# A change to a kernel

A Trainium2 kernel in raw Bass. Each change is traced through the code before it is run; then its result is given, and at the end why.

## The inputs

From the reference program:

~~~python
D_MODEL = 1024
BATCH = 1
SEQ = 2048
DEPTH = 1
CHUNK = 64
MIX_WIDTH = D_MODEL
ATTN_WIDTH = MIX_WIDTH // 2
SGU_WIDTH = MIX_WIDTH - ATTN_WIDTH
HEAD_DIM = 64
N_HEADS = ATTN_WIDTH // HEAD_DIM
KV_HEADS = 2
GQA_GROUP = N_HEADS // KV_HEADS
WINDOW = 128
WINDOW_CHUNKS = WINDOW // CHUNK
ROPE_THETA = 10000.0
SGU_BLOCK = 128
SGU_GROUPS = 4
SGU_GROUP_DIM = SGU_WIDTH // SGU_GROUPS
Q_DIM = N_HEADS * HEAD_DIM
KV_DIM = KV_HEADS * HEAD_DIM
IN_DIM = Q_DIM + 2 * KV_DIM + 2 * SGU_WIDTH
D_FF = int(math.ceil((8 * D_MODEL / 3) / 256) * 256)
NORM_EPS = 1e-6
NEG_INF = -1e30
kernel_name = "hymba_swa_sink_gmlp_sandwich_block"
_drawn_inputs = setup_inputs
def setup_inputs(seed: int = 0) -> dict:
    key = jax.random.key(seed)
    ks = jax.random.split(key, 18)
    f32 = jnp.float32
    def gain(k, n):
        return 1.0 + 0.05 * jax.random.normal(k, (DEPTH, n), f32)
    return {
        "x": jax.random.normal(ks[0], (BATCH, SEQ, D_MODEL), f32),
        "norm_mix_pre": gain(ks[1], D_MODEL),
        "norm_mix_post": gain(ks[2], D_MODEL),
        "w_in": jax.random.normal(ks[3], (DEPTH, D_MODEL, IN_DIM), f32) * D_MODEL ** -0.5,
        "attn_sinks": 0.5 * jax.random.normal(ks[4], (DEPTH, N_HEADS), f32),
        "sgu_ln_g": gain(ks[5], SGU_WIDTH),
        "sgu_ln_b": 0.02 * jax.random.normal(ks[6], (DEPTH, SGU_WIDTH), f32),
        "sgu_w": jax.random.normal(ks[7], (DEPTH, SGU_GROUPS, SGU_BLOCK, SGU_BLOCK), f32) * SGU_BLOCK ** -0.5,
        "sgu_b": 1.0 + 0.1 * jax.random.normal(ks[8], (DEPTH, SGU_GROUPS, SGU_BLOCK), f32),
        "norm_out_attn": gain(ks[9], ATTN_WIDTH),
        "norm_out_sgu": gain(ks[10], SGU_WIDTH),
        "w_out": jax.random.normal(ks[11], (DEPTH, MIX_WIDTH, D_MODEL), f32) * MIX_WIDTH ** -0.5,
        "norm_ffn_pre": gain(ks[12], D_MODEL),
        "norm_ffn_post": gain(ks[13], D_MODEL),
        "w_gate": jax.random.normal(ks[14], (DEPTH, D_MODEL, D_FF), f32) * D_MODEL ** -0.5,
        "w_up": jax.random.normal(ks[15], (DEPTH, D_MODEL, D_FF), f32) * D_MODEL ** -0.5,
        "w_down": jax.random.normal(ks[16], (DEPTH, D_FF, D_MODEL), f32) * D_FF ** -0.5,
    }
def setup_inputs(seed=0):
    import zlib
    import numpy as np
    out = dict(_drawn_inputs(seed))
    spreads = {}
    factors = {'attn_sinks': 8.0, 'sgu_ln_g': 3.015, 'sgu_ln_b': 7.019}
    for name, (base, spread) in spreads.items():
        noise = np.random.default_rng([zlib.crc32(name.encode()), seed]).standard_normal(out[name].shape)
        drawn = base * np.exp(spread * noise) if base else spread * noise
        out[name] = __import__('jax').numpy.asarray(drawn.astype(out[name].dtype))
    for name, factor in factors.items():
        out[name] = (out[name] * factor).astype(out[name].dtype)
    return out
~~~

## The kernel

This version passes the check below. Parts that the changes do not touch are left out, as marked.

~~~python
import numpy as np
import concourse.bass as bass
from concourse import mybir
F32 = mybir.dt.float32
F32R = mybir.dt.float32r
BF16 = mybir.dt.bfloat16
ALU = mybir.AluOpType
ACT = mybir.ActivationFunctionType
AX_X = mybir.AxisListType.X
P = 128
SEQ, D = 2048, 1024
KD = D // P
TILES = SEQ // P
HD, NH, KVH = 64, 8, 2
PAIRS = NH // KVH
AW = NH * HD
SW = 512
SG = SW // P
CH = 64
QKV = AW + 2 * KVH * HD
WIN = QKV + 2 * SW
DFF = 2816
BLK = 1024
NB = SEQ // BLK
BT = BLK // P
BP = BT // 2
GW = 256
NG = DFF // GW
GROUPS = NB * NG
HK = KD // 2
Q = HK * P
ZQ = QKV // 2
NP = TILES // 2
NQ = NP - 1
A11, A12, A22, L1, L2, L3, L4 = range(7)
B12, B22, B11, B21, R3, R1, R2, R4 = range(8)
UP_PRODUCTS = [(A11, B11), (L1, R1), (L2, R2), (L3, R3), (A12, B21), (L4, B22), (A22, R4)]
DOWN_PRODUCTS = [A11, L2, L3, A22, L1, L4, A12]
EPS = 1e-6
NEG = -1e30
def build_kernel(nc, x, x_q, w_uv, w_qkv, w_out, w_gu, w_dn, gain_in, gain_out, post_mix, pre_ffn,
                 post_ffn, sinks, ln_g, ln_b, sgu_wt, sgu_bt, rope, out):
    mix_d = nc.dram_tensor("mix_d", (SEQ, D), F32).ap()
    hl_d = nc.dram_tensor("hl_d", (NP, P, 2, 7, Q), F32).ap()
    x1_d = nc.dram_tensor("x1_d", (SEQ, D), F32).ap()
    h2_d = nc.dram_tensor("h2_d", (NB, P, BP, 7, Q), F32).ap()
    act_d = nc.dram_tensor("act_d", (NB, P, 7, BP, NG, P), F32).ap()
    KB = 1024
    START = 1152
    def at(name, kb, shape, dt=F32):
        return nc.alloc_sbuf_tensor_at(name, [P] + list(shape), dt, offset=START + int(kb * KB))
    w_at = [168 - 16 * i for i in range(7)]
    wu_raw = [at(f"wu_raw{i}", kb + 8, [HK, SW]) for i, kb in enumerate(w_at)]
    wu_lo = [at(f"wu_lo{i}", kb + 8, [HK, SW], F32R) for i, kb in enumerate(w_at)]
    wu_hi = [at(f"wu_hi{i}", kb, [HK, SW], F32R) for i, kb in enumerate(w_at)]
    lb_raw = [at(f"lb_raw{i}", 30 * i, [8, Q]) for i in range(2)]
    lb_lo = [at(f"lb_lo{i}", 30 * i, [8, Q], F32R) for i in range(2)]
    lb_hi = [at(f"lb_hi{i}", 30 * i + 16, [7, Q], F32R) for i in range(2)]
    xs = [at(f"xs{i}", 60 + 4 * i, [D]) for i in range(2)]
    lng, lnb = at("lng", 68, [SW]), at("lnb", 70, [SW])
    bp1, bp5, bu2, bu3 = (at(n, 184 + 2 * i, [SW]) for i, n in enumerate(("bp1", "bp5", "bu2", "bu3")))
    bv12, bv21, bv22 = (at(n, 192 + 2 * i, [SW]) for i, n in enumerate(("bv12", "bv21", "bv22")))
    gu = [at(f"gu{i}", 198 + 2 * i, [SW]) for i in range(2)]
    tn = [at(f"tn{i}", 202 + 2 * i, [SW]) for i in range(2)]
    vn = [at(f"vn{i}", 206 + 2 * i, [SW]) for i in range(2)]
# ... lines 66 to 72 stand in the diff
    wq_in = {q: at(f"wq_in{q}", kb, [HK, ZQ]) for q, kb in ((B22, 8), (B21, 0), (B12, 60), (B11, 22))}
    wq_r1, wq_r2 = at("wq_r1", 16, [HK, ZQ]), at("wq_r2", 22, [HK, ZQ])
    xa_raw = [at(f"xa_raw{i}", w_at[5 + i] + 12, [2, Q]) for i in range(2)]
    aO = at("aO", 0, [AW])
    cs = at("cs", 60, [TILES, 96])
    mixA = [at(f"mixA{i}", 66 + 2 * i, [AW]) for i in range(2)]
    squaresA = at("squaresA", 70, [AW], BF16)
    ap1, ap5, au2, au3 = (at(n, 184 + 1.5 * i, [ZQ]) for i, n in enumerate(("ap1", "ap5", "au2", "au3")))
    ropeA, ropeB = at("ropeA", 190, [AW + P]), at("ropeB", 192.5, [AW + P])
    krot = at("krot", 195, [P])
    z = [at(f"z{i}", 196 + 3 * i, [QKV]) for i in range(2)]
    qrot, qT = at("qrot", 202, [AW]), at("qT", 204, [AW])
    kA = [at(f"kA{i}", 206 + 0.5 * i, [P]) for i in range(2)]
    kB = at("kB", 207, [P])
    vA = [at(f"vA{i}", 207.5 + 0.5 * i, [P]) for i in range(3)]
    vB = [at(f"vB{i}", 209 + 0.5 * i, [P]) for i in range(2)]
    probs = at("probs", 210, [NH * P])
    probsT = at("probsT", 214, [NH * P])
    raw_at = [116, 116, 116, 100, 84, 116, 100, 84]
    wo_hi_at = [180, 148, 168, 176, 156, 136, 144, 124]
    wo_lo_at = [164, 132, 172, 152, 160, 140, 120, 128]
    wout_raw = [at(f"wout_raw{c}", kb, [D]) for c, kb in enumerate(raw_at)]
    wout_hi = [at(f"wout_hi{c}", kb, [D], F32R) for c, kb in enumerate(wo_hi_at)]
    wout_lo = [at(f"wout_lo{c}", kb, [D], F32R) for c, kb in enumerate(wo_lo_at)]
    mixT_hi = [at(f"mixT_hi{i}", 32 + 4 * i, [D], F32R) for i in range(2)]
    mixT_lo = [at(f"mixT_lo{i}", 40 + 4 * i, [D], F32R) for i in range(2)]
    mixin = [at(f"mixin{i}", 48 + 4 * i, [D]) for i in range(2)]
    xres = [at(f"xres{i}", 56 + 4 * i, [D]) for i in range(2)]
    ytmp = at("ytmp", 112, [D])
    quarters = at("quarters", 202, [8, Q])
    postm = at("postm", 188, [D])
    pref = at("pref", 184, [D])
    h2n = at("h2n", 116, [D])
    squares2 = at("squares2", 200, [D], BF16)
    s_at = [0, 16, 64, 168, 152, 120, 136]
    s_raw = [at(f"s_raw{i}", kb + 8, [BP, Q]) for i, kb in enumerate(s_at)]
    s_hi = [at(f"s_hi{i}", kb, [BP, Q], F32R) for i, kb in enumerate(s_at)]
    s_lo = [at(f"s_lo{i}", kb + 8, [BP, Q], F32R) for i, kb in enumerate(s_at)]
    t_at = [80, 32]
    t_raw = [at(f"t_raw{u}", kb, [8, Q]) for u, kb in enumerate(t_at)]
    t_lo = [at(f"t_lo{u}", kb, [8, Q], F32R) for u, kb in enumerate(t_at)]
    t_hi = [at(f"t_hi{u}", kb + 16, [7, Q], F32R) for u, kb in enumerate(t_at)]
    th = [at(f"th{i}", 184 + 2 * i, [512]) for i in range(2)]
    v12, v21, u2, u3, p1, p5, v22 = (at(n, 188 + 2 * i, [512]) for i, n in enumerate(("v12", "v21", "u2", "u3", "p1", "p5", "v22")))
    ac = at("ac", 202, [8, 512])
    sil = at("sil", 110, [4, 512])
    tb_hi_at, tb_lo_at = [0, 22], [80, 44]
    tb_raw = [at(f"tb_raw{i}", kb, [NG, 512]) for i, kb in enumerate(tb_lo_at)]
    tb_sub = [at(f"tb_sub{i}", kb, [NG, 512]) for i, kb in enumerate(tb_hi_at)]
    tb_hi = [at(f"tb_hi{i}", kb, [NG, 512], F32R) for i, kb in enumerate(tb_hi_at)]
    tb_lo = [at(f"tb_lo{i}", kb, [NG, 512], F32R) for i, kb in enumerate(tb_lo_at)]
    sb_raw = [at(f"sb_raw{i}", kb, [NG, P]) for i, kb in enumerate((102, 130))]
    sb_hi = [at(f"sb_hi{i}", kb, [NG, P], F32R) for i, kb in enumerate((66, 119))]
    sb_lo = [at(f"sb_lo{i}", kb + 5.5, [NG, P], F32R) for i, kb in enumerate((66, 119))]
    y = at("y", 144, [TILES, D])
    postf = at("postf", 208, [D])
    squares3 = at("squares3", 212, [D], BF16)
    x1r = [at(f"x1r{i}", 110 + 4 * i, [D]) for i in range(2)]
    place = [218.0]
    def small(name, *shape):
        t = at(name, place[0], shape)
        place[0] += (4 * int(np.prod(shape)) + 31) // 32 * 32 / KB
        return t
    ident = small("ident", P)
# ... lines 137 to 174 left out
    w_sum, w_hi_done, w_split = sem("w_sum"), sem("w_hi_done"), sem("w_split")
# ... lines 176 to 209 left out
    tb_in, tb_sub_in = [sem(f"tb_in{i}") for i in range(4)], pair("tb_sub_in")
    tb_sum, tb_hi_done, tb_split = sem("tb_sum"), sem("tb_hi_done"), sem("tb_split")
    sb_in = pair("sb_in")
    sb_hi_done, sb_split = sem("sb_hi_done"), sem("sb_split")
    dn_done, y_added = sem("dn_done"), sem("y_added")
    ssf_done, msf_ready, rstdf_ready = sem("ssf_done"), sem("msf_ready"), sem("rstdf_ready")
    ssl_done, tail_done = sem("ssl_done"), sem("tail_done")
    yf_done, out_done, x1r_in, out_stored = sem("yf_done"), sem("out_done"), pair("x1r_in"), sem("out_stored")
    def rows(t):
        return bass.ds(t * P, P)
    def flat(ap):
        return ap.rearrange("p a n -> p (a n)")
    def chunk(c):
        return slice(c * P, (c + 1) * P)
    def final_tile(f):
        return 2 * f + 1 if f < TILES // 2 else 2 * f - TILES
    def add_x1(e, f):
        t = final_tile(f)
        e.wait_ge(x1r_in[f % 2], 16 * (f // 2 + 1))
        e.wait_ge(yf_done, f + 1)
        e.tensor_tensor(y[:, t, :], y[:, t, :], x1r[f % 2][:, :], ALU.add).then_inc(out_done, 1)
    def over_groups(e, body):
        for b in range(NB):
            body(b * NG, b, True, False)
            with e.Fori(1, NG - 1) as g:
                body(b * NG + g, b, False, False)
            body(b * NG + NG - 1, b, False, True)
    block = nc.Block()
    with block:
        @block.sync
        def _(e):
            e.dma_start(gq[:, :], gain_in).then_inc(gains_in, 16)
            def load_xq(j):
                if j >= 2:
                    e.wait_ge(in_done, 7 * (j - 1))
                if j >= 3:
                    e.wait_ge(hl_out, 64 * (j - 2))
                e.dma_start(lb_raw[j % 2][:, 0:4, :], x_q[NP - 1 - j, :, :, :]).then_inc(xq_in[j % 2], 16)
            def load_xs(j):
                for par in range(2):
                    if j:
                        e.wait_ge(ssx_done, 2 * j)
                    e.dma_start(xs[par][:, :], x[rows(2 * (NP - 1 - j) + par), :]).then_inc(xs_in[par], 16)
            def store_hl(j, c):
                first, end = ((1, 4), (4, 8))[c]
                e.wait_ge(lsplit, 3 * j + (1, 3)[c])
                e.dma_start(hl_d[NP - 1 - j, :, 0, first - 1:end - 1, :],
                            lb_hi[j % 2][:, first - 1:end - 1, :].bitcast(F32)).then_inc(hl_out, 16)
                e.dma_start(hl_d[NP - 1 - j, :, 1, first - 1:end - 1, :],
                            lb_lo[j % 2][:, first:end, :].bitcast(F32)).then_inc(hl_out, 16)
            def store_mixB(j):
                for i, par in enumerate((1, 0)):
                    e.wait_ge(mix_done, 2 * j + i + 1)
                    e.dma_start(mix_d[rows(2 * (NP - 1 - j) + par), AW:D], sB[par][:, :]).then_inc(mixB_out[par], 16)
            e.dma_start(lb_raw[0][:, 0:2, :], x_q[NP - 1, :, 0:2, :]).then_inc(xq_half, 16)
            e.dma_start(wu_b11[:, 0:2, :], w_uv[2, :, 0:2, :]).then_inc(w_in_loaded[B11], 16)
            e.dma_start(wu_b11[:, 2:4, :], w_uv[2, :, 2:4, :]).then_inc(b11_rest, 16)
            e.dma_start(lb_raw[0][:, 2:4, :], x_q[NP - 1, :, 2:4, :]).then_inc(xq_in[0], 16)
            e.dma_start(wu_b12[:, 0:2, :], w_uv[0, :, 0:2, :]).then_inc(w_in_loaded[B12], 16)
            e.dma_start(wu_b12[:, 2:4, :], w_uv[0, :, 2:4, :]).then_inc(b12_rest, 16)
            for dst, q in ((wu_b22, B22), (wu_b21, B21)):
                e.dma_start(dst[:, :, :], w_uv[q, :, :, :]).then_inc(w_in_loaded[q], 16)
            load_xq(1)
            load_xs(0)
# ... lines 274 to 281 stand in the diff
            load_xs(3)
            for j in range(2, NP - 1):
                load_xq(j + 1)
                if j == 2:
                    store_hl(j, 0)
                    store_hl(j, 1)
                store_mixB(j - 2)
                if j + 2 < NP:
                    load_xs(j + 2)
                if j > 2:
                    store_hl(j, 0)
                    store_hl(j, 1)
            def load_wq(q):
                e.dma_start(wq_in[q][:, :, :], w_qkv[q, :, :, :]).then_inc(w_in_loaded[q], 16)
            e.wait_ge(ssx_done, TILES)
            load_wq(B12)
            e.wait_ge(in_done, 7 * (NP - 2) + 4)
            e.wait_ge(hl_out, 64 * (NP - 2))
            load_wq(B11)
            load_wq(B22)
            e.wait_ge(in_done, 7 * (NP - 2) + 5)
            load_wq(B21)
            store_mixB(NP - 3)
            def load_hl_hi(p):
                b = (p + 1) % 2
                e.dma_start(lb_hi[b][:, :, :].bitcast(F32), hl_d[p, :, 0, :, :]).then_inc(hl_in[b], 16)
            def load_hl_lo(p):
                b = (p + 1) % 2
                e.dma_start(lb_lo[b][:, 1:8, :].bitcast(F32), hl_d[p, :, 1, :, :]).then_inc(hl_in[b], 16)
            def store_mixA(k):
                e.wait_ge(mix_done, TILES + k + 1)
                e.dma_start(mix_d[rows(k), 0:AW], mixA[k % 2][:, :]).then_inc(mixA_out[k % 2], 16)
            def load_mix(k):
                if k < 2:
                    e.wait_ge(in_done, 7 * (2 * NP - 1))
                else:
                    e.wait_ge(mixT_full, 2 * k - 2)
                e.wait_ge(mixA_out[k % 2], 16 * (k // 2 + 1))
                e.wait_ge(mixB_out[k % 2], 16 * NP)
                e.dma_start(mixin[k % 2][:, :], mix_d[rows(k), :]).then_inc(mix_in[k % 2], 16)
            def load_x(k):
                e.dma_start(xres[k % 2][:, :], x[rows(k), :]).then_inc(xres_in[k % 2], 16)
            def load_wout(c):
                if c >= 5:
                    e.wait_ge(wout_split, c - 2)
                elif c in (1, 2):
                    e.wait_ge(wout_split, c)
                e.dma_start(wout_raw[c][:, :], w_out[chunk(c), :]).then_inc(wout_in[c], 16)
            e.wait_ge(w_sum, 4 + 3)
            e.dma_start(cs[:, :, :], rope).then_inc(cs_in, 16)
            e.wait_ge(w_sum, 4 + 4)
            e.wait_ge(w_split, 9 + 3)
            load_hl_hi(1)
            store_mixB(NP - 2)
            e.wait_ge(w_sum, 4 + 4)
            e.wait_ge(w_split, 9 + 6)
            load_hl_lo(1)
            store_mixB(NP - 1)
            for j in range(NP - 1):
                if j + 2 < NP - 1:
                    e.wait_ge(in_done, 7 * (NP + j + 1))
                    load_hl_hi(j + 2)
                    load_hl_lo(j + 2)
                if j == 3:
# ... lines 346 to 510 left out
            for c, half in enumerate((slice(512, D), slice(0, 512))):
# ... lines 512 to 592 left out
                if j:
                    rms_A(2 * j - 1)
                if j + 1 < NP:
                    lower_right(j + 1)
                    rotate(2 * j + 2)
                else:
                    rms_mix(0)
                rms_A(2 * j)
            rms_y(0)
            rms_A(TILES - 1)
            for k in range(1, TILES):
                rms_mix(k)
                rms_y(k)
            e.wait_ge(ssy_done, TILES)
            for f in range(TILES):
                e.wait_ge(msf_ready, f + 1)
                if f >= 2:
                    e.wait_ge(yf_done, f - 1)
                e.tensor_tensor(rstdf[:, f % 2:f % 2 + 1], msf[:, f % 2:f % 2 + 1], mhalf[:, 0:1],
                                ALU.pow).then_inc(rstdf_ready, 1)
                if f < TILES - 1:
                    add_x1(e, f)
        @block.scalar
        def _(e):
            def first_hi(h):
                e.wait_ge((xq_half, xq_in[0])[h], 16)
                quads = slice(2 * h, 2 * h + 2)
                for k in range(HK):
                    ins = e.activation(lb_hi[0][:, quads, chunk(k)], lb_raw[0][:, quads, chunk(k)], ACT.Copy,
                                       scale=gq[:, 8 * h + k:8 * h + k + 1])
                ins.then_inc(lhi_done, 2 - h)
            def scale_xq(j):
                q = lb_raw[j % 2]
                e.wait_ge(xq_in[j % 2], 16 * (j // 2) + 16)
                for kh in range(2):
                    for k in range(HK):
                        quads = q[:, 2 * kh:2 * kh + 2, k * P:(k + 1) * P]
                        ins = e.activation(quads, quads, ACT.Copy, scale=gq[:, 8 * kh + k:8 * kh + k + 1])
                ins.then_inc(xq_scaled, 1)
            def left_hi(j, c):
                b = j % 2
                first, end = ((1, 4), (4, 6), (6, 8))[c]
                if c:
                    e.wait_ge(lsum_done, 4 * (j - 1) + 2 * c)
                else:
                    e.wait_ge(xq_scaled, j)
                if 2 <= j < NP:
                    e.wait_ge(in_done, 7 * (j - 1))
                    if j >= 3:
                        e.wait_ge(hl_out, 64 * (j - 2))
                e.activation(lb_hi[b][:, first - 1:end - 1, :], lb_raw[b][:, first:end, :], ACT.Copy).then_inc(lhi_done, 1)
            def wu_hi_part(slot, src, ks=slice(0, HK)):
                e.activation(wu_hi[slot][:, ks, :], src[:, ks, :], ACT.Copy).then_inc(w_hi_done, 1)
            def stats_x(j):
                if j:
                    e.wait_ge(rstdx_ready, j)
                for par in range(2):
                    e.wait_ge(xs_in[par], 16 * (j + 1))
                    e.activation(squaresx[par][:, :], xs[par][:, :], ACT.Square,
                                 accum_out=ssx[:, par:par + 1]).then_inc(ssx_done, 1)
                e.wait_ge(ssx_done, 2 * j + 2)
                e.activation(msx[:, :], ssx[:, :], ACT.Copy, scale=1.0 / D, bias=EPS).then_inc(msx_ready, 1)
            def uv_copy(j, c):
                e.wait_ge(in_done, 7 * j + c + 1)
# ... lines 657 to 663 stand in the diff
                if j and par:
                    e.wait_ge(rsmix_ready, j)
                e.activation(squaresB[par][:, :], sB[par][:, :], ACT.Square, accum_out=ssB[:, par:par + 1]).then_inc(ssmix_done, 1)
            def mean_B(j):
                e.wait_ge(ssmix_done, 2 * j + 2)
                e.activation(msB[:, :], ssB[:, :], ACT.Copy, scale=1.0 / SW, bias=EPS).then_inc(msmix_ready, 1)
            def mix_B(j):
                e.wait_ge(rsmix_ready, j + 1)
                for par in (1, 0):
                    e.activation(sB[par][:, :], sB[par][:, :], ACT.Copy, scale=rsB[:, par:par + 1]).then_inc(mix_done, 1)
            def gelu_v(j, par):
                r = rstdx[:, 2 * (NP - 1 - j) + par:2 * (NP - 1 - j) + par + 1]
                dst = (bv12, bv22)[par]
                if par:
                    e.wait_ge(rstdx_ready, j + 1)
                if j:
                    e.wait_ge((v12_first, v22_first)[par], j)
                    e.activation(dst[:, :], dst[:, :], ACT.Gelu, scale=r).then_inc(gel_done, 1)
# ... lines 682 to 688 stand in the diff
                if j == 0:
                    e.wait_ge(in_done, 6 + par)
                    src = GU[0][3 * par]
                elif par:
                    e.wait_ge(v21_first, j)
                    src = bv21[:, :]
                else:
                    e.wait_ge(in_done, 7 * j + 5)
                    src = GU[j % 2][0]
                if j:
                    e.wait_ge(sB_done, 2 * j)
                e.activation(gu[par][:, :], src, ACT.Gelu, scale=r).then_inc(gel_done, 1)
            def wq_hi_part(i):
                e.wait_ge(in_done, 7 * (NP - 1) + i + 1)
                t = UP_PRODUCTS[i][1]
                if t < R3:
                    src = wq_in[t]
                    e.wait_ge(w_in_loaded[t], 32 if t != B11 else 32)
                else:
                    src = {R1: wq_r1, R2: wq_r2}[t] if t in (R1, R2) else wq_raw[i]
                    e.wait_ge(w_sum, 4 + {R1: 1, R2: 2, R3: 3, R4: 4}[t])
                e.activation(wq_hi[i][:, :, :], src[:, :, :], ACT.Copy).then_inc(w_hi_done, 1)
            e.wait_ge(gains_in, 16)
            first_hi(0)
            e.wait_ge(w_in_loaded[B11], 16)
            wu_hi_part(0, wu_b11, slice(0, 2))
            e.wait_ge(b11_rest, 16)
            wu_hi_part(0, wu_b11, slice(2, 4))
            first_hi(1)
            e.wait_ge(w_in_loaded[B12], 16)
            e.activation(wu_hi[6][:, 0:2, :], wu_b12[:, 0:2, :], ACT.Copy).then_inc(b12_hi, 1)
            e.wait_ge(b12_rest, 16)
            wu_hi_part(6, wu_b12, slice(2, 4))
            e.wait_ge(w_in_loaded[B22], 16)
            wu_hi_part(5, wu_b22)
            e.wait_ge(w_in_loaded[B21], 16)
            wu_hi_part(4, wu_b21)
            scale_xq(1)
            e.wait_ge(w_sum, 1)
            wu_hi_part(1, wu_raw[1])
# ... lines 729 to 743 stand in the diff
            gelu_u(0, 1)
            uv_copy(1, 1)
            scale_xq(2)
            left_hi(2, 0)
            gelu_v(1, 1)
            stats_x(2)
            left_hi(2, 1)
            left_hi(2, 2)
            gelu_u(1, 0)
            gelu_v(1, 0)
            gelu_u(1, 1)
            squares_B(0, 1)
            squares_B(0, 0)
            mean_B(0)
            for j in range(2, NP):
                ahead = j + 1 < NP
                if j == 2:
                    mix_B(0)
                uv_copy(j, 0)
                if j == 2:
                    scale_xq(j + 1)
                elif ahead:
                    stats_x(j + 1)
                else:
                    wq_hi_part(0)
                uv_copy(j, 1)
                if ahead:
                    if j > 2:
                        scale_xq(j + 1)
                    left_hi(j + 1, 0)
                    if j == 2:
                        stats_x(j + 1)
                else:
                    wq_hi_part(1)
                    wq_hi_part(2)
                squares_B(j - 1, 1)
                gelu_v(j, 1)
                if ahead:
                    left_hi(j + 1, 1)
                else:
                    wq_hi_part(3)
                gelu_u(j, 0)
                squares_B(j - 1, 0)
                mean_B(j - 1)
                if ahead:
                    left_hi(j + 1, 2)
                else:
                    wq_hi_part(4)
                mix_B(j - 1)
                gelu_v(j, 0)
                if not ahead:
                    wq_hi_part(5)
                gelu_u(j, 1)
            def qkv_copy(p, c):
                e.wait_ge(in_done, 7 * (NP + p) + c + 1)
                e.wait_ge((u2_first, v22_first)[c], NQ + p)
                e.activation((ap1, ap5)[c][:, :], QB[c], ACT.Copy).then_inc(in_copied, 1)
            def upper_left(p):
                e.wait_ge(in_done, 7 * (NP + p) + 5)
                if p:
                    e.wait_ge(rope_mul, 6 * p - 3)
                else:
                    e.wait_ge(sB_done, TILES)
                e.activation(z[0][:, 0:ZQ], QB[0], ACT.Copy).then_inc(z11_done, 1)
# ... lines 808 to 853 left out
            def again_hi(c):
# ... lines 855 to 859 left out
                else:
                    left_hi(NP, c)
# ... lines 862 to 1088 left out
        def _(e):
            def first_lo(h):
                e.wait_ge(lhi_done, 2 + h)
                quads = slice(2 * h, 2 * h + 2)
                for k in range(HK):
# ... lines 1094 to 1111 left out
                e.wait_ge(lhi_done, 3 * j + c + 1)
                e.tensor_tensor(lb_lo[b][:, first:end, :], lb_raw[b][:, first:end, :],
                                lb_hi[b][:, first - 1:end - 1, :].bitcast(F32), ALU.subtract).then_inc(lsplit, 1)
            def wu_lo_part(slot, src, done, ks=slice(0, HK)):
                e.wait_ge(w_hi_done, done)
                e.tensor_tensor(wu_lo[slot][:, ks, :], src[:, ks, :], wu_hi[slot][:, ks, :].bitcast(F32),
                                ALU.subtract).then_inc(w_split, 1)
            def wu_sum(i):
                if i == 1:
                    e.wait_ge(b11_rest, 16)
                    for ks in (slice(0, 2), slice(2, 4)):
                        e.wait_ge(w_in_loaded[B12] if ks.start == 0 else b12_rest, 16)
                        ins = e.tensor_tensor(wu_raw[1][:, ks, :], wu_b12[:, ks, :], wu_b11[:, ks, :], ALU.subtract)
                        if ks.start == 0:
                            wu_lo_part(5, wu_b22, 4)
                    ins.then_inc(w_sum, 1)
                if i == 2:
                    e.wait_ge(w_in_loaded[B22], 16)
                    e.wait_ge(w_sum, 1)
                    e.tensor_tensor(wu_raw[2][:, :, :], wu_b22[:, :, :], wu_raw[1][:, :, :],
                                    ALU.subtract).then_inc(w_sum, 1)
                if i == 3:
                    e.tensor_tensor(wu_raw[3][:, :, :], wu_b22[:, :, :], wu_b12[:, :, :], ALU.subtract).then_inc(w_sum, 1)
                if i == 6:
                    e.wait_ge(w_in_loaded[B21], 16)
                    e.wait_ge(w_sum, 2)
                    e.wait_ge(in_done, 3)
                    e.tensor_tensor(wu_raw[6][:, :, :], wu_b21[:, :, :], wu_raw[2][:, :, :],
                                    ALU.subtract).then_inc(w_sum, 1)
            def gate(j, par):
                n = 2 * j + 1 - par
                bank = GU[j % 2][2 + par]
                e.wait_ge(g_full, n + 1)
                e.wait_ge(gel_done, 4 * j + (2, 4)[par])
                if j:
                    e.wait_ge(mixB_out[par], 16 * j)
                for g in range(SG):
                    ins = e.scalar_tensor_tensor(out=sB[par][:, chunk(g)], in0=bank[:, chunk(g)], scalar=sgub[:, g:g + 1],
                                                 in1=gu[par][:, chunk(g)], op0=ALU.add, op1=ALU.mult)
                ins.then_inc(sB_done, 1)
            def norm_stats(j, par):
                n = 2 * j + 1 - par
                src = (bv12, bv22)[par]
                e.wait_ge(gel_done, 4 * j + (3, 1)[par])
                e.bn_stats(st6[:, par, :], src[:, :]).then_inc(norm_step, 1)
                e.wait_ge(norm_step, 4 * n + 1)
                e.bn_aggr(mv[:, par, :], st6[:, par, :]).then_inc(norm_step, 1)
                e.wait_ge(norm_step, 4 * n + 2)
                e.tensor_scalar(varm[:, par:par + 1], mv[:, par, 1:2], EPS, None, ALU.add).then_inc(norm_step, 1)
                if n == 0:
                    e.wait_ge(consts, 16 * 6)
                e.scalar_tensor_tensor(out=tn[par][:, :], in0=src[:, :], scalar=mv[:, par, 0:1], in1=lng[:, :],
                                       op0=ALU.subtract, op1=ALU.mult).then_inc(norm_step, 1)
            def normed(j, par):
                n = 2 * j + 1 - par
                e.wait_ge(rstdv_ready, n + 1)
                e.wait_ge(norm_step, 4 * n + 4)
                if j:
                    e.wait_ge(g_full, n - 1)
                else:
                    e.wait_ge(w_sum, 4)
                e.scalar_tensor_tensor(out=vn[par][:, :], in0=tn[par][:, :], scalar=rstdv[:, par:par + 1], in1=lnb[:, :],
                                       op0=ALU.mult, op1=ALU.add).then_inc(vn_ready, 1)
            def uv_u2(j):
# ... lines 1176 to 1182 stand in the diff
                e.wait_ge(u2_first, j)
                if j > 1:
                    e.wait_ge(v22_first, j - 1)
                e.tensor_tensor(bu3[:, :], GU[j % 2][3], bu2[:, :], ALU.add).then_inc(u3_first, 1)
            def uv_corner(j):
                e.wait_ge(in_copied, 2 * j)
                e.wait_ge(u3_first, j)
                e.wait_ge(norm_step, 4 * (2 * j - 1))
                e.tensor_tensor(bv22[:, :], bu3[:, :], bp5[:, :], ALU.add).then_inc(v22_first, 1)
            def uv_upper(j):
                e.wait_ge(in_done, 7 * j + 6)
                e.wait_ge(norm_step, 8 * j)
                e.tensor_tensor(bv12[:, :], GU[j % 2][1], bu2[:, :], ALU.add).then_inc(v12_first, 1)
            def uv_lower(j):
                e.wait_ge(in_done, 7 * j + 7)
                e.wait_ge(gel_done, 4 * j)
                e.tensor_tensor(bv21[:, :], GU[j % 2][3], bu2[:, :], ALU.add).then_inc(v21_first, 1)
            def wq_sum(t):
                if t == R1:
                    e.wait_ge(in_done, 7 * (NP - 1))
                    e.wait_ge(w_in_loaded[B12], 32)
                    e.wait_ge(w_in_loaded[B11], 32)
                    e.tensor_tensor(wq_r1[:, :, :], wq_in[B12][:, :, :], wq_in[B11][:, :, :],
                                    ALU.subtract).then_inc(w_sum, 1)
                if t == R2:
                    e.wait_ge(w_in_loaded[B22], 32)
                    e.wait_ge(w_split, 9 + 1)
                    e.wait_ge(w_sum, 4 + 1)
                    e.tensor_tensor(wq_r2[:, :, :], wq_in[B22][:, :, :], wq_r1[:, :, :],
                                    ALU.subtract).then_inc(w_sum, 1)
                if t == R3:
                    e.wait_ge(in_done, 7 * (NP - 1) + 4)
                    e.tensor_tensor(wq_raw[3][:, :, :], wq_in[B22][:, :, :], wq_in[B12][:, :, :],
                                    ALU.subtract).then_inc(w_sum, 1)
                if t == R4:
                    e.wait_ge(in_done, 7 * NP)
                    e.wait_ge(w_in_loaded[B21], 32)
                    e.wait_ge(w_sum, 4 + 2)
                    e.tensor_tensor(wq_raw[6][:, :, :], wq_in[B21][:, :, :], wq_r2[:, :, :],
                                    ALU.subtract).then_inc(w_sum, 1)
            def wq_lo_part(i):
                t = UP_PRODUCTS[i][1]
                src = wq_in[t] if t < R3 else {R1: wq_r1, R2: wq_r2}[t] if t in (R1, R2) else wq_raw[i]
                e.wait_ge(w_hi_done, 9 + i + 1)
                e.tensor_tensor(wq_lo[i][:, :, :], src[:, :, :], wq_hi[i][:, :, :].bitcast(F32), ALU.subtract).then_inc(w_split, 1)
            e.wait_ge(gains_in, 16)
            first_lo(0)
            wu_lo_part(0, wu_b11, 1, slice(0, 2))
            wu_lo_part(0, wu_b11, 2, slice(2, 4))
            first_lo(1)
            e.wait_ge(b12_hi, 1)
            e.tensor_tensor(wu_lo[6][:, 0:2, :], wu_b12[:, 0:2, :], wu_hi[6][:, 0:2, :].bitcast(F32),
                            ALU.subtract).then_inc(b12_split, 1)
            wu_lo_part(6, wu_b12, 3, slice(2, 4))
            wu_sum(1)
            wu_lo_part(4, wu_b21, 5)
            wu_sum(2)
            left_sums(1)
# ... lines 1241 to 1252 stand in the diff
            normed(0, 1)
            uv_corner(1)
            norm_stats(0, 0)
            left_sums(2)
            normed(0, 0)
            left_lo(2, 0)
            norm_stats(1, 1)
            uv_upper(1)
            left_lo(2, 1)
            gate(0, 1)
            gate(0, 0)
            uv_lower(1)
            left_lo(2, 2)
            normed(1, 1)
            norm_stats(1, 0)
            normed(1, 0)
            for j in range(2, NP):
                ahead = j + 1 < NP
                if not ahead:
                    wq_sum(R1)
                    wq_lo_part(0)
                    wq_sum(R2)
                uv_u2(j)
                gate(j - 1, 1)
                if ahead:
                    left_sums(j + 1)
                uv_u3(j)
                uv_corner(j)
                if ahead:
                    left_lo(j + 1, 0)
                else:
                    wq_lo_part(1)
                    wq_sum(R3)
                gate(j - 1, 0)
                if ahead:
                    norm_stats(j, 1)
                    left_lo(j + 1, 1)
                    uv_upper(j)
                    left_lo(j + 1, 2)
                    normed(j, 1)
                    norm_stats(j, 0)
                    uv_lower(j)
                    normed(j, 0)
                else:
                    uv_upper(j)
                    norm_stats(j, 1)
                    wq_lo_part(2)
                    normed(j, 1)
                    uv_lower(j)
                    wq_sum(R4)
                    wq_lo_part(3)
                    norm_stats(j, 0)
                    wq_lo_part(4)
                    normed(j, 0)
            def qkv_u2(p):
                e.wait_ge(in_done, 7 * (NP + p) + 3)
                e.wait_ge(in_copied, 2 * (NQ + p) + 1)
                e.tensor_tensor(au2[:, :], QB[2], ap1[:, :], ALU.add).then_inc(u2_first, 1)
            def qkv_u3(p):
                e.wait_ge(in_done, 7 * (NP + p) + 4)
                e.wait_ge(u2_first, NQ + p + 1)
                if p:
                    e.wait_ge(v22_first, NQ + p)
# ... lines 1316 to 1564 left out
            def t_lo_parts(n, u):
                e.wait_ge(tsum_done, 4 * n + 4)
                for c, (first, end) in enumerate(((1, 4), (4, 6), (6, 8))):
# ... lines 1568 to 1786 left out
            for c, half in enumerate((slice(512, D), slice(0, 512))):
# ... lines 1788 to 1791 left out
        def _(e):
# ... lines 1793 to 1799 left out
            def uv_first():
# ... lines 1801 to 1803 left out
                for left, bank in first:
                    for k in range(HK):
# ... lines 1806 to 1810 left out
                for left, bank in first:
                    for k in range(HK):
# ... lines 1813 to 1819 left out
                for slot, split, lefts, banks in ((6, 3, (1, 0), (c12, c22)), (5, 4, (2, 3), (c12, c22)),
# ... lines 1821 to 1823 left out
                    for left, bank in zip(lefts, banks):
                        for k in range(HK):
# ... lines 1826 to 1832 left out
                            ins = e.matmul(bank, lo, wu_hi[slot][:, k, :], start=False, stop=slot < 6 and k == HK - 1,
                                           skip_group_check=True)
                        ins.then_inc(in_done, 1)
            def uv_product(j, i):
# ... lines 1837 to 1857 left out
                for k in range(HK):
# ... lines 1859 to 1862 left out
                    ins = e.matmul(bank, lo, wu_hi[i][:, k, :], start=False, stop=k == HK - 1, skip_group_check=True)
# ... lines 1864 to 1891 left out
            def qkv_product(p, i, ks=range(HK)):
# ... lines 1893 to 1914 left out
                for k in ks:
# ... lines 1916 to 1919 left out
                    ins = e.matmul(bank, lo, wq_hi[i][:, k, :], start=False, stop=k == HK - 1, skip_group_check=True)
                if ks[-1] == HK - 1:
# ... lines 1922 to 1933 left out
            def scores(k):
# ... lines 1935 to 1942 left out
                for i in range(PAIRS):
                    for half, window in enumerate((kA[k % 2], kB)):
# ... lines 1945 to 1956 left out
            def weighted(k):
# ... lines 1958 to 1965 left out
                for h in range(NH):
                    kv = h // PAIRS
                    for half, vals in enumerate((vA[k % 3], vB[k % 2])):
# ... lines 1969 to 2071 left out
            def up_half(n, g, u, first, begin):
                for i, (s, t) in enumerate(UP_PRODUCTS):
# ... lines 2074 to 2095 left out
                    for k in range(HK):
# ... lines 2097 to 2100 left out
                        ins = e.matmul(bank, lo, s_hi[i][:, :, w], start=False, stop=k == HK - 1, skip_group_check=True)
# ... lines 2102 to 2135 left out
def kernel(x, norm_mix_pre, norm_mix_post, w_in, attn_sinks, sgu_ln_g, sgu_ln_b, sgu_w, sgu_b,
# ... lines 2137 to 2141 left out
    def halves(w, n):
        w = w.reshape(2, HK, P, 2, n).transpose(0, 3, 2, 1, 4)
        return np.stack([w[0, 1], w[1, 1], w[0, 0], w[1, 0]])
    def quads(w):
        w = np.asarray(w)[0].reshape(2, HK, P, NG, 2, P).transpose(3, 2, 0, 4, 1, 5)
# ... lines 2147 to 2149 left out
    arrays = {
        "x": np.asarray(x)[0],
        "x_q": np.asarray(x)[0].reshape(NP, 2, P, 2, HK, P).transpose(0, 5, 1, 3, 4, 2)
        .reshape(NP, P, 4, Q)[:, :, [2, 0, 1, 3]],
        "w_uv": halves(np.asarray(w_in)[0][:, QKV:], SW), "w_qkv": halves(np.asarray(w_in)[0][:, :QKV], ZQ),
# ... lines 2155 to 2171 left out
~~~

## The check

Each version is built for the chip and then run in the instruction-level simulator with its race detector on. The run must end, and the outputs must be finite and agree with the reference within bounds. A version can fail by a data race, a semaphore race, a deadlock, NaN or inf, wrong values, a read of memory that it has not written, or a refusal by the build. The simulator fills memory that was never written with NaN and refuses most reads of bytes that still belong to an earlier tile.

## Change 1, to the kernel above

~~~diff
--- before.py
+++ after.py
@@ -66,7 +66,7 @@
     sB = [at(f"sB{i}", 210 + 2 * i, [SW]) for i in range(2)]
     squaresx = [at(f"squaresx{i}", 60 + 4 * i, [D], BF16) for i in range(2)]
     squaresB = [at(f"squaresB{i}", 216 + i, [SW], BF16) for i in range(2)]
-    wu_b22, wu_b11, wu_b21, wu_b12 = (at(n, 184 + 8 * i, [HK, SW]) for i, n in enumerate(("wu_b22", "wu_b11", "wu_b21", "wu_b12")))
+    wu_b11, wu_b22, wu_b21, wu_b12 = (at(n, 184 + 8 * i, [HK, SW]) for i, n in enumerate(("wu_b11", "wu_b22", "wu_b21", "wu_b12")))
     wq_raw = [at(f"wq_raw{i}", kb + 6, [HK, ZQ]) for i, kb in enumerate(w_at)]
     wq_lo = [at(f"wq_lo{i}", kb + 6, [HK, ZQ], F32R) for i, kb in enumerate(w_at)]
     wq_hi = [at(f"wq_hi{i}", kb, [HK, ZQ], F32R) for i, kb in enumerate(w_at)]
@@ -274,8 +274,8 @@
             e.dma_start(sgu_w[:, :, :], sgu_wt).then_inc(consts, 16)
             for dst, src in ((sgub, sgu_bt), (sinkb, sinks), (lng, ln_g), (lnb, ln_b), (gcol_out, gain_out)):
                 e.dma_start(dst[:, :], src).then_inc(consts, 16)
+            load_xq(2)
             load_xs(1)
-            load_xq(2)
             load_xs(2)
             store_hl(1, 0)
             store_hl(1, 1)
@@ -657,7 +657,7 @@
                 if j > 1:
                     e.wait_ge((u2_first, v22_first)[c], j - 1)
                 if j == 1:
-                    e.wait_ge(w_sum, 4)
+                    e.wait_ge(w_sum, 1)
                 e.activation((bp1, bp5)[c][:, :], GU[j % 2][c], ACT.Copy).then_inc(in_copied, 1)
             def squares_B(j, par):
                 e.wait_ge(sB_done, 2 * j + 2 - par)
@@ -682,7 +682,7 @@
                 else:
                     e.wait_ge(in_done, 4 + par)
                     e.wait_ge(w_split, 2)
-                    e.wait_ge(w_sum, 1)
+                    e.wait_ge(w_sum, 4)
                     e.activation(dst[:, :], GU[0][1 + par], ACT.Gelu, scale=r).then_inc(gel_done, 1)
             def gelu_u(j, par):
                 r = rstdx[:, 2 * (NP - 1 - j) + par:2 * (NP - 1 - j) + par + 1]
@@ -729,15 +729,15 @@
             left_hi(1, 0)
             e.wait_ge(w_sum, 2)
             wu_hi_part(2, wu_raw[2])
+            left_hi(1, 1)
+            left_hi(1, 2)
             stats_x(0)
-            left_hi(1, 1)
-            stats_x(1)
-            left_hi(1, 2)
             e.wait_ge(w_sum, 3)
-            wu_hi_part(3, wu_raw[3])
-            e.wait_ge(w_sum, 4)
             wu_hi_part(6, wu_raw[6])
             uv_copy(1, 0)
+            e.wait_ge(w_sum, 4)
+            wu_hi_part(3, wu_raw[3])
+            stats_x(1)
             gelu_v(0, 1)
             gelu_u(0, 0)
             gelu_v(0, 0)
@@ -1176,7 +1176,7 @@
                 e.wait_ge(in_done, 7 * j + 3)
                 e.wait_ge(in_copied, 2 * j - 1)
                 if j == 1:
-                    e.wait_ge(w_sum, 4)
+                    e.wait_ge(w_sum, 1)
                 e.tensor_tensor(bu2[:, :], GU[j % 2][2], bp1[:, :], ALU.add).then_inc(u2_first, 1)
             def uv_u3(j):
                 e.wait_ge(in_done, 7 * j + (5 if j == 1 else 4))
@@ -1241,12 +1241,12 @@
             left_lo(1, 0)
             wu_lo_part(1, wu_raw[1], 6)
             left_lo(1, 1)
-            wu_sum(3)
             wu_sum(6)
             wu_lo_part(2, wu_raw[2], 7)
+            wu_sum(3)
             left_lo(1, 2)
-            wu_lo_part(3, wu_raw[3], 8)
-            wu_lo_part(6, wu_raw[6], 9)
+            wu_lo_part(3, wu_raw[3], 9)
+            wu_lo_part(6, wu_raw[6], 8)
             uv_u2(1)
             norm_stats(0, 1)
             uv_u3(1)
~~~

### Trace

1. Hunks in order.
- Staging addresses: `wu_b11` becomes 184-192 KB and `wu_b22` 192-200. `wu_b21` stays 200-208 and `wu_b12` 208-216 (4*512*4 = 8192 bytes each).
- Sync queue: `load_xq(2)` goes ahead of `load_xs(1)`.
- `uv_copy(1, c)`: wait on `w_sum` 4 becomes 1.
- `gelu_v(0, par)`: wait on `w_sum` 1 becomes 4.
- ACT order: `left_hi(1,1)`, `left_hi(1,2)`, `stats_x(0)`, hi of slot 6 at `w_sum` 3, `uv_copy(1,0)`, hi of slot 3 at `w_sum` 4, `stats_x(1)`.
- `uv_u2(1)`: wait on `w_sum` 4 becomes 1.
- Vector order: `wu_sum(6)`, lo of slot 2, `wu_sum(3)`, `left_lo(1,2)`; lo of slots 3 and 6 wait for 9 and 8.

2. Who overlays the staging now? `bp1`, `bp5`, `bu2`, `bu3` (184-192) lie on `wu_b11`. `bv12`, `bv21`, `bv22`, `gu[0]` (192-200) lie on `wu_b22`. `gu[1]`, `tn`, `vn[0]` lie on `wu_b21`; `vn[1]` and `sB` on `wu_b12`, as before.

3. Can `uv_copy(1,0)` overwrite live `wu_b11` at `w_sum` 1? Its readers are ACT's two hi parts (earlier on ACT), vector's `wu_lo_part(0, ...)` pair, and `wu_sum(1)`. Vector is strict FIFO, and only the second half of `wu_sum(1)` carries `.then_inc(w_sum, 1)`. `wu_sum(3)` reads `wu_b22` and `wu_b12`, at 192 and 208, so a `bp1` write at 184 ahead of it harms nothing. `bp5` has the same cover.

4. `bu2` and `bu3` are vector writes behind the wait for `w_sum` 1 in `uv_u2(1)`, which covers vector's own `wu_b11` reads; ACT's reads were awaited through `w_hi_done` 1 and 2. Ordered.

5. Does `w_sum` 4 protect `wu_b22` from `gelu_v(0,1)` into `bv22`? Increments now run sum(1)=1, sum(2)=2, sum(6)=3, sum(3)=4. The last reader of `wu_b22` is sum(3), the fourth; `wu_lo_part(5, wu_b22, 4)` ran inside sum(1). `gelu_u(0,0)` into `gu[0]` at 198 follows on ACT, so the same wait covers it. `gu[1]` at 200 needs sum(6), the third: covered. `tn[1]`, `vn` and `sB` are vector writes behind vector's wait for `gel_done` 1, which `gelu_v(0,1)` raises after its wait for `w_sum` 4, and ACT's hi reads of `wu_b21` and `wu_b12` ended by counts 5 and 3.

6. Do the numbers name the right data? ACT waits for `w_sum` 3 and reads `wu_raw[6]`: sum(6) is third. It waits for 4 and reads `wu_raw[3]`: sum(3) is fourth. `w_hi_done` runs 1, 2 (slot 0), 3 (slot 6, B12), 4 (slot 5), 5 (slot 4), 6 (slot 1), 7 (slot 2), 8 (slot 6, R4), 9 (slot 3). The lo parts wait for 9 on slot 3 and 8 on slot 6, which matches. `w_split` keeps its order: slot 3 eighth, slot 6 ninth. A tensor-queue wait on `w_split` keeps its meaning; the waits in `uv_product` are left out.

7. In-place reuse: `wu_raw[2]` shares bytes with `wu_lo[2]`. `wu_sum(6)` reads it before `wu_lo_part(2, ..., 7)` overwrites it. `wu_raw[6]` lies on B12's low part; `e.wait_ge(in_done, 3)` remains. ACT's overwrite of `wu_hi[6]` follows through `w_sum` 3.

8. Is there a cycle, since ACT now waits for `in_done` 8 before hi of slot 3? Count 8 is the first product of j=1, `(A11, B11)` on slot 0. It needs lb[1], from `left_hi(1,0)` and `left_lo(1,0)`, both earlier. Wave 0 shows slots 0, 6, 5 and 4, split by count 5. Vector meanwhile needs hi 7 and `lhi_done` 6, both issued before ACT's stop, so sum(3) is reached. Only lo of slot 3 waits for 9, and product 3 lies behind count 8. `uv_u3(1)` waits for 12, after that.

9. Could the sync queue close a cycle? `load_xq(2)` waits for `in_done` 7, which ACT's wait for 8 implies. Next `load_xs(1)` waits for `ssx_done` 2 from `stats_x(0)`, earlier on ACT. `stats_x(1)` then gets its data and `rstdx_ready` 1; the producer is left out, but `stats_x(0)` still precedes it. `load_xs(2)` waits for 4, the stores for `lsplit` 4 and 6, and `load_xs(3)` for 6 from `stats_x(2)`. `stats_x(2)` needs `scale_xq(2)` first, whose load is already issued. The queue drains.

10. `left_hi(1,1)` and `left_hi(1,2)` need `lsum_done` 2 and 4, both from `left_sums(1)`, which vector issued earlier. `lhi_done` still counts 5 and 6 in order.

11. No fault follows from the printed lines. The riskiest access is `uv_copy(1,0)` writing `bp1` while sums still run; the swapped addresses and `e.wait_ge(w_sum, 1)` close it. The remainder is an unseen tensor wait that might count `w_hi_done` 8 as slot 3. A pass is expected.

Verdict before the run: it passes the check (chance of passing: 88 in 100).

### Result

The version passed the check.

## Why change 1 passed

A near version read memory that it had not written, or went out of bounds:

~~~text
RuntimeError: Attempt to read data for sbuf tensor wu_b11_99 (id: 56) accessed memory that's potentially conflicting with
  - bp1_80 (line 51, 
~~~

From that version to this one:

~~~diff
--- before.py
+++ after.py
@@ -67,5 +67,5 @@
     squaresx = [at(f"squaresx{i}", 60 + 4 * i, [D], BF16) for i in range(2)]
     squaresB = [at(f"squaresB{i}", 216 + i, [SW], BF16) for i in range(2)]
-    wu_b22, wu_b11, wu_b21, wu_b12 = (at(n, 184 + 8 * i, [HK, SW]) for i, n in enumerate(("wu_b11", "wu_b22", "wu_b21", "wu_b12")))
+    wu_b11, wu_b22, wu_b21, wu_b12 = (at(n, 184 + 8 * i, [HK, SW]) for i, n in enumerate(("wu_b11", "wu_b22", "wu_b21", "wu_b12")))
     wq_raw = [at(f"wq_raw{i}", kb + 6, [HK, ZQ]) for i, kb in enumerate(w_at)]
     wq_lo = [at(f"wq_lo{i}", kb + 6, [HK, ZQ], F32R) for i, kb in enumerate(w_at)]
~~~

The tightest place is the early copy of a partial product. `uv_copy(1, 0)` now writes `bp1`, at 184 KB, after `e.wait_ge(w_sum, 1)`; ACT's earlier wait has already reached `w_sum` 3. The sums run 1, 2, 6, 3, so `wu_sum(3)` may still be reading `wu_b22` and `wu_b12`. The line that keeps this right is the placement `wu_b11, wu_b22, wu_b21, wu_b12 = (at(n, 184 + 8 * i, ...`. It puts B11 under `bp1`, and the last vector read of B11 is in `wu_sum(1)`, which raises `w_sum` to 1. B22 sits at 192 to 200 KB, where `gelu_v(0, 1)` and the ACT work after it wait for `w_sum` 4.

The near version differs only in that line. Its left side binds the variable `wu_b22` to the tensor labelled `wu_b11`, at 184 KB. So the message's read of `wu_b11_99` is a read through the variable `wu_b22`, and the reader is likely `wu_sum(3)`, after `bp1` had taken the bytes. The message does not name the instruction. In the kernel before the change B22 also lay at 184 KB, but `uv_copy` waited for `w_sum` 4, after every sum.

The rule comes from code and message: an overlay may be written only after the old data's last read.

On a chip. No chip run of this version is shown, and a pass in the simulator leaves that open.

The trace in hindsight. Step 3 decided it: B11's last reader ends at `w_sum` 1, while `wu_sum(3)` reads 192 and 208 KB. Step 5 gives the other half, B22 until `w_sum` 4.

Step 8 overstates what is printed: "Wave 0 shows slots 0, 6, 5 and 4". The printed tuple names only slots 6 and 5; the rest was inferred. Its placing of product 3 behind count 8 also rests on left-out lines. Recounted and correct: `w_hi_done` 8 and 9, the in-place order of slots 2 and 6, `in_done` 8 and 12, `lsum_done` 2 and 4. The pass settles, for the simulator, the doubt of step 11 about an unseen tensor wait on `w_hi_done`, and the producer of `rstdx_ready` left open in step 9.

To carry over. When a wait on a running count is lowered for a write into reused bytes, list which buffer lies at that address through the variable the code reads, not its label, and check that its last reader comes at or before that count in the new order.
